# A change to a kernel

A Trainium2 kernel in Tile. Each change is traced through the code before it is run; then its result is given, and at the end why.

## The inputs

From the reference program:

~~~python
D_MODEL = 2048
BATCH = 1
SEQ = 256
DEPTH = 1
HY_WIDTH = D_MODEL // 2
ATT_WIDTH = D_MODEL - HY_WIDTH
HY_ORDER = 2
HY_SHORT = 3
HY_EMB = 33
HY_BANDS = (HY_EMB - 1) // 2
HY_FFN = 64
HY_DIRS = 2
HY_TARGET = 1e-2
HY_FAST_DECAY = 0.3
HY_SLOW_DECAY = 1.5
HEAD_DIM = 128
N_HEADS = ATT_WIDTH // HEAD_DIM
N_KV_HEADS = 2
Q_PER_KV = N_HEADS // N_KV_HEADS
KV_WIDTH = N_KV_HEADS * HEAD_DIM
ROPE_THETA = 10000.0
ROPE_AXIS_DIM = HEAD_DIM // 2
GRID_W = 64
Q_BLOCK = 128
IN_WIDTH = (HY_ORDER + 1) * HY_WIDTH + ATT_WIDTH + 2 * KV_WIDTH
N_EXPERTS = 16
EXPERT_FF = 1536
CAPACITY_FACTOR = 2
NORM_EPS = 1e-6
DN_ALPHA = (2 * DEPTH) ** 0.25
DN_BETA = (8 * DEPTH) ** -0.25
kernel_name = "hymba_hyena_gqa_axial_ec_moe_deepnorm"
~~~

The reference program's inputs, by name, type and shape:

~~~text
x: float32 [1, 256, 2048]
w_in: float32 [2048, 4608]
b_in: float32 [4608]
hy_conv_w: float32 [3, 3072]
hy_conv_b: float32 [3072]
hy_ffn_w1: float32 [33, 64]
hy_ffn_b1: float32 [64]
hy_sin_f1: float32 [64]
hy_ffn_w2: float32 [64, 64]
hy_ffn_b2: float32 [64]
hy_sin_f2: float32 [64]
hy_ffn_w3: float32 [64, 4096]
hy_decay: float32 [2, 2, 1024]
hy_skip: float32 [2, 1024]
q_norm: float32 [128]
k_norm: float32 [128]
g_hy: float32 [1024]
g_attn: float32 [1024]
w_out: float32 [2048, 2048]
ln1_g: float32 [2048]
ln1_b: float32 [2048]
w_router: float32 [2048, 16]
b_router: float32 [16]
w_gate: float32 [16, 2048, 1536]
w_up: float32 [16, 2048, 1536]
w_down: float32 [16, 1536, 2048]
ln2_g: float32 [2048]
ln2_b: float32 [2048]
~~~

## The kernel

This version passes the check below. Parts that the changes do not touch are left out, as marked.

~~~python
import math
from contextlib import ExitStack
import numpy as np
import concourse.bass as bass
import concourse.tile as tile
from concourse import mybir
F32 = mybir.dt.float32
FR = mybir.dt.float32r
AF = mybir.ActivationFunctionType
ALU = mybir.AluOpType
AX = mybir.AxisListType
D = 2048
L = 256
KD = D // 128
HW = 1024
NCT = HW // 128
NH = 8
E = 16
FF = 1536
CAP = 32
EPS = 1e-6
ALPHA = 2.0 ** 0.25
SLOT = 3072
# ... lines 24 to 29 stand in the diff
    tau = i + 0.5
    k = np.stack([i, 255 - i])
    th = 2.0 * math.pi * (k + 0.5) / 512.0
    ang = tau[:, None, None] * th[None]
    cf, sf = np.cos(ang), np.sin(ang)
    l = 2 * i[:, None] + np.arange(2)[None]
    al = l[:, :, None] * th[0][None, None]
    fc, fs = np.cos(al), np.sin(al)
    ic = np.cos(ang).transpose(2, 1, 0) / 256.0
    si = np.sin(ang).transpose(2, 1, 0) / 256.0
    f4 = np.float32
    inv = f4(1.0) / (f4(10000.0) ** (np.arange(0, 64, 2, dtype=f4) / f4(64)))
    tok = np.arange(L)
    rang = np.concatenate([(tok // 64).astype(f4)[:, None] * inv, (tok % 64).astype(f4)[:, None] * inv], 1)
    rc, rs = np.cos(rang), np.sin(rang)
    rc2 = np.concatenate([rc, rc], 1).reshape(2, 128, 128).transpose(1, 0, 2)
# ... lines 46 to 52 stand in the diff
    emb = np.concatenate([t[:, None], np.cos(f * w), -np.sin(f * w)], 1).astype(f4)
    embt = emb[l.T.reshape(-1)].T
    sel = np.zeros((128, 16), f4)
    for g in range(4):
        sel[32 * g + np.arange(16), np.arange(16)] = 1.0
    base = np.concatenate([np.eye(128, dtype=f4), sel, np.tile(np.arange(1, 33, dtype=f4), (128, 1)),
                           np.ones((128, 1), f4)], 1)
    return np.ascontiguousarray(mix), np.ascontiguousarray(embt), np.ascontiguousarray(base)
def layout(i):
# ... lines 62 to 68 left out
    dei = np.concatenate([np.arange(0, 128, 2), np.arange(1, 128, 2)])
    cols = []
    qo, ko, vo = 3 * HW, 3 * HW + 1024, 3 * HW + 1280
    cols += [ko + dei, ko + 128 + dei, vo + np.arange(128), vo + 128 + np.arange(128)]
# ... lines 73 to 79 stand in the diff
    hp = np.zeros((128, NCT, 18), np.float32)
    for j in range(3):
        s = slice(j * HW, (j + 1) * HW)
        hp[:, :, 5 * j] = n["b_in"][s].reshape(NCT, 128).T
# ... lines 84 to 90 left out
    wr = np.zeros((128, KD, 32), np.float32)
    wr[:, :, :E] = n["w_router"].reshape(KD, 128, E).transpose(1, 0, 2)
    o["par"] = c(np.concatenate([ln(n["ln1_g"]), ln(n["ln1_b"]), wr.reshape(128, -1),
                                 np.broadcast_to(n["b_router"], (128, E)), n["g_attn"].reshape(NH, 128).T,
                                 hp.reshape(128, -1)], 1))
    nrm = []
# ... lines 97 to 113 stand in the diff
         "w_gate", "w_up", "w_down", "rows"]
# ... lines 115 to 141 stand in the diff
    par = per.tile([128, 712], F32, name="par")
    ident = base[:, 0:128]
    sel = base[:, 128:144]
    iota = base[:, 144:176]
    ones = base[:, 176:177]
    g1, b1 = par[:, 0:16], par[:, 16:32]
    wr = par[:, 32:544].rearrange("p (k e) -> p k e", e=32)
    br = par[:, 544:560]
    g_att = par[:, 560:568]
    hp = par[:, 568:712].rearrange("p (c n) -> p c n", n=18)
    mh = per.tile([128, 8], F32, name="mh")
    V.memset(mh, -0.5)
# ... lines 154 to 217 stand in the diff
        for cst in PI2:
# ... lines 219 to 239 stand in the diff
    sqh = pb.tile([128, L], F32, name="sqh")
    rr = per.tile([128, 2, 2], F32, name="rr")
    kT = pa.tile([128, 2, L], F32, name="kT")
    vt = pa.tile([128, 2, 2, 128], F32, name="vt")
    rsq = pa.tile([128, 2, NH], F32, name="rsq")
# ... lines 245 to 252 stand in the diff
                k = 2 * kp + kk
                c = slice(kk * 384, (kk + 1) * 384)
                for t in range(2):
# ... lines 256 to 263 stand in the diff
        for t in range(2):
            if i < 2:
                vs = slice(256, 384) if i == 0 else slice(0, 128)
                V.tensor_tensor(vt[:, t, i, :], ps[t][:, vs], bq[:, vs], op=ALU.add)
            qs = slice(0, 256) if i == 0 else slice(128, 384) if i == 1 else slice(0, 384)
# ... lines 269 to 285 left out
        for t in range(2):
# ... lines 287 to 291 left out
            for z in range(2):
                V.tensor_tensor(tb[:, :n, z * 64:(z + 1) * 64], raw[:, t, :n, (1 - z) * 64:(2 - z) * 64],
                                tabs[:, m, 1, t, None, z * 64:(z + 1) * 64].to_broadcast([128, n, 64]),
                                op=ALU.mult)
            V.tensor_tensor(ta[:, :n], ta[:, :n], tb[:, :n], op=ALU.add)
            if m == 1:
# ... lines 298 to 304 stand in the diff
                dst = kT[:, j, :]
            else:
                dst = wk.tile([128, L], F32, name="qT", bufs=3)
                qts[heads[j]] = dst
            S.activation(dst, pt, AF.Copy)
            if m == 0:
                attend(heads[j])
# ... lines 312 to 318 stand in the diff
        V.tensor_reduce(st[:, :, 0], ps, axis=AX.X, op=ALU.max)
        V.tensor_tensor(st[:, :, 1], st[:, :, 0], nrsq[:, :, h], op=ALU.mult)
        p = wk.tile([128, 2, L], F32, name="p", bufs=1)
        for t in range(2):
            S.activation(p[:, t, :], ps[:, t, :], AF.Exp, bias=st[:, t, 1:2], scale=rsq[:, t, h:h + 1],
                         accum_out=st[:, t, 2:3])
# ... lines 325 to 337 stand in the diff
        V.scalar_tensor_tensor(mxl[:, 8 + h, :], po, g_att[:, h:h + 1], mxh[:, 8 + h, :].bitcast(F32),
                               op0=ALU.mult, op1=ALU.subtract)
        if h == 0:
            S.activation(sqa, po, AF.Square)
        else:
            sq = wk.tile([128, L], F32, name="sq", bufs=1)
# ... lines 344 to 370 stand in the diff
            V.tensor_tensor(gt[:, :, z, 0, :], od, ev, op=ALU.add)
            if z == 0:
                V.tensor_tensor(gt[:, :, z, 1, :], ev, od, op=ALU.subtract)
            else:
                V.tensor_tensor(gt[:, :, z, 1, :], od, ev, op=ALU.subtract)
        return gt
    def conv(u, gt, o, dcol):
# ... lines 378 to 389 stand in the diff
        t1 = wk.tile([128, 2, 2, 128], F32, name="t1", bufs=1)
        t2 = wk.tile([128, 2, 2, 128], F32, name="t2", bufs=1)
        V.tensor_tensor(t1, pu, gt[:, o], op=ALU.mult)
# ... lines 393 to 399 stand in the diff
        y = wk.tile([128, L], F32, name="y", bufs=1)
        V.scalar_tensor_tensor(y[:, 128:256], u[:, 128:256], dcol, pab[:, 0, :], op0=ALU.mult, op1=ALU.add)
        V.scalar_tensor_tensor(y[:, 0:128], u[:, 0:128], dcol, pab[:, 0, ::-1], op0=ALU.mult, op1=ALU.add)
# ... lines 403 to 413 stand in the diff
            for kk in range(2):
                k = 2 * kp + kk
                for j in range(3):
                    c = slice(kk * 384 + j * 128, kk * 384 + (j + 1) * 128)
                    o = os_[j]
                    T.matmul(o, h[:, c], xh[:, k, :], start=k == 0 and j != 1, stop=False, skip_group_check=True)
                    T.matmul(o, h[:, c], xl[:, k, :], start=False, stop=False, skip_group_check=True)
                    T.matmul(o, l[:, c], xh[:, k, :], start=False, stop=k == KD - 1, skip_group_check=True)
        us = []
        for j in range(3):
            pd = wk.tile([128, L + 2], F32, name="pd", bufs=2)
            G.memset(pd[:, 0:L + 2:L + 1], 0.0)
            cc = lambda m: hp[:, ct, 5 * j + m:5 * j + m + 1]
            S.activation(pd[:, 1:L + 1], os_[j], AF.Identity, bias=cc(0))
            u = wk.tile([128, L], F32, name=f"u{j}", bufs=2)
            S.activation(u, pd[:, 1:L + 1], AF.Identity, bias=cc(4), scale=cc(2))
# ... lines 430 to 435 stand in the diff
        V.tensor_tensor(us[2], us[2], y, op=ALU.mult)
        y = us[2]
        S.activation(mxh[:, ct, :], y, AF.Copy, scale=hp[:, ct, 17:18])
        V.scalar_tensor_tensor(mxl[:, ct, :], y, hp[:, ct, 17:18], mxh[:, ct, :].bitcast(F32),
                               op0=ALU.mult, op1=ALU.subtract)
        if ct == 0:
            G.tensor_tensor(sqh, y, y, op=ALU.mult)
        else:
            sq = wk.tile([128, L], F32, name="sqy", bufs=1)
# ... lines 445 to 484 stand in the diff
                    k = 8 * half + 2 * kp + kk
                    c = slice(kk * cn, (kk + 1) * cn)
                    first, last = kp + kk == 0, kp == 3 and kk == 1
                    for t in range(2):
# ... lines 489 to 575 stand in the diff
    def onehot(e0, n):
        for t in range(2):
# ... lines 578 to 694 stand in the diff
        s.close()
def kernel(**inputs):
    import concourse.bacc as _bacc
# ... lines 698 to 710 left out
~~~

## The check

Each version is built for the chip and then run in the instruction-level simulator with its race detector on. The run must end, and the outputs must be finite and agree with the reference within bounds. A version can fail by a data race, a semaphore race, a deadlock, NaN or inf, wrong values, a read of memory that it has not written, or a refusal by the build. The simulator fills memory that was never written with NaN and refuses most reads of bytes that still belong to an earlier tile. Tile gives a tile its slot at its first write; tiles of one tag take their slots in the order in which the code first writes them, while other ready work may be reordered; a deadlock over slots is found when the kernel is built.

## Change 1, to the kernel above

~~~diff
--- before.py
+++ after.py
@@ -24,6 +24,9 @@
 OUT_CHUNKS = [(0, 384), (384, 384), (768, 384), (1152, 384), (1536, 256), (1792, 256)]
 EG = 4
 MAGIC = 12582912.0
+RA, RB, RC_ = 3, 6, 2
+NSPLIT = 4
+WARM = 4
 PI2 = [6.28125, 0.0019350051879882812, 3.0199159819e-07]
 def constants():
     i = np.arange(128)
@@ -46,7 +49,7 @@
     rs2 = np.concatenate([-rs, rs], 1).reshape(2, 128, 128).transpose(1, 0, 2)
     t = np.linspace(0.0, 1.0, L, dtype=f4)
     nt = -t[l]
-    mix = [cf, sf, fc, fs, ic, si, rc2, rs2, nt]
+    mix = [cf, sf, fc, fs, ic, si, nt, rc2, rs2]
     mix = np.concatenate([m.reshape(128, -1).astype(f4) for m in mix], 1)
     w = f4(2.0 * math.pi) * np.arange(L, dtype=f4)[:, None] / f4(L)
     f = np.linspace(1e-4, 15, 16, dtype=f4)[None]
@@ -73,7 +76,7 @@
     cols += [qo + h * 128 + dei for h in range(NH)]
     qkv = np.concatenate(cols)
     hy = np.concatenate([j * HW + ct * 128 + np.arange(128) for ct in range(NCT) for j in range(3)])
-    perm = np.concatenate([qkv, hy])
+    perm = np.concatenate([hy, qkv])
     w = n["w_in"][:, perm].reshape(2, 8, 128, 12, 384)
     o["win"] = c(w.transpose(3, 0, 2, 1, 4).reshape(12, 2, 128, SLOT))
     o["bqkv"] = c(n["b_in"][qkv].reshape(1, 1536))
@@ -97,17 +100,19 @@
     for g in (n["q_norm"], n["k_norm"]):
         nrm += [g[0::2], g[1::2], g[1::2], g[0::2]]
     o["nrm"] = c(np.concatenate(nrm).reshape(1, 512))
-    o["ffn"] = c(np.concatenate([n["hy_ffn_w2"], n["hy_ffn_b1"][:, None], n["hy_sin_f1"][:, None],
-                                 n["hy_ffn_b2"][:, None], n["hy_sin_f2"][:, None]], 1))
+    ffn = np.concatenate([n["hy_ffn_w2"], n["hy_ffn_b1"][:, None], n["hy_sin_f1"][:, None],
+                          n["hy_ffn_b2"][:, None], n["hy_sin_f2"][:, None]], 1)
+    o["ffn"] = c(np.concatenate([ffn, ffn], 0))
     o["emb"] = c(np.concatenate([embt, n["hy_ffn_w1"]], 1))
-    o["w3"] = c(n["hy_ffn_w3"].reshape(64, 4, NCT, 128).transpose(2, 0, 1, 3).reshape(NCT, 64, 512))
+    w3 = n["hy_ffn_w3"].reshape(64, 4, NCT, 128).transpose(2, 0, 1, 3).reshape(NCT, 64, 512)
+    o["w3"] = c(np.concatenate([w3, w3], 1))
     o["dec"] = c(n["hy_decay"].reshape(4, NCT, 128).transpose(1, 0, 2).reshape(NCT, 1, 512))
     wo = n["w_out"].reshape(2, 8, 128, D)
     o["wo"] = c(np.concatenate([wo[:, :, :, a:a + b].transpose(0, 2, 1, 3).reshape(2, 128, 8 * b)
                                 for a, b in OUT_CHUNKS], 2))
     for k in ("w_gate", "w_up"):
         o[k] = c(n[k].reshape(E, 8, 2, 128, FF).transpose(0, 1, 3, 2, 4).reshape(E, 8, 128, SLOT))
-    o["w_down"] = c(n["w_down"].reshape(E, 4, 3, 128, 2, 1024).transpose(0, 4, 1, 3, 2, 5).reshape(E, 8, 128, SLOT))
+    o["w_down"] = c(n["w_down"].reshape(E, 12, 128, 8, 256).transpose(0, 3, 2, 1, 4).reshape(E, 8, 128, SLOT))
     o["rows"] = c(np.stack([n["ln1_g"], n["ln1_b"], n["ln2_g"], n["ln2_b"]]).reshape(1, 4 * D))
     return o
 ORDER = ["mixc", "base", "xt", "xr", "win", "bqkv", "par", "nrm", "ffn", "emb", "w3", "dec", "wo",
@@ -115,27 +120,27 @@
 def body(tc, a, out, upto=None):
     nc = tc.nc
     V, S, G, T, Q = nc.vector, nc.scalar, nc.gpsimd, nc.tensor, nc.sync
-    PSUM = bass.MemoryType.PSUM
     main = ExitStack()
     def bcast(ap, n, off=0):
         return bass.AP(tensor=ap.tensor, offset=ap.offset + off, ap=[[0, 128], [1, n]])
     per = main.enter_context(tc.tile_pool(name="per", bufs=1, side="left"))
-    ring_a = main.enter_context(tc.tile_pool(name="ra", bufs=3, side="left"))
+    ring_a = main.enter_context(tc.tile_pool(name="ra", bufs=RA, side="left"))
     s1b = ExitStack()
     pb = s1b.enter_context(tc.tile_pool(name="pb", bufs=1, side="left"))
     s1a = ExitStack()
     pa = s1a.enter_context(tc.tile_pool(name="pa", bufs=1, side="right"))
     wk = s1a.enter_context(tc.tile_pool(name="wk", bufs=2, side="right"))
-    sps = ExitStack()
-    ps_ip = sps.enter_context(tc.tile_pool(name="ps_ip", bufs=2, space=PSUM))
-    ps_f = sps.enter_context(tc.tile_pool(name="ps_f", bufs=1, space=PSUM))
-    ps_m = sps.enter_context(tc.tile_pool(name="ps_m", bufs=3, space=PSUM))
+    psum = main.enter_context(tc.tile_pool(name="psum", bufs=2, space=bass.MemoryType.PSUM))
     rings = [ring_a]
     state = {"n": 0}
     def slot():
         p = rings[state["n"] % len(rings)]
         state["n"] += 1
         return p.tile([128, SLOT], F32, name="w", tag="w")
+    def bank(shape, tag="m"):
+        return psum.tile(shape, F32, name=tag, tag=tag, bufs=4 if tag == "m" else 2)
+    def big(dt=F32):
+        return per.tile([128, 4096], dt, name="big", tag="big", bufs=2)
     def dump(t, cols):
         Q.dma_start(out.rearrange("b s d -> (b s) d")[:t.shape[0], :cols], t)
     base = per.tile([128, 177], F32, name="base")
@@ -154,64 +159,65 @@
     def rsqrt(o, v, shape):
         G.tensor_tensor(o, v, mh[:, 0:1].to_broadcast(shape) if len(shape) == 2 else
                         mh[:, None, 0:1].to_broadcast(shape), op=ALU.pow)
-    emb = pa.tile([33, 320], F32, name="emb")
-    Q.dma_start(emb, a["emb"])
-    ffn = pa.tile([64, 68], F32, name="ffn")
-    Q.dma_start(ffn, a["ffn"])
-    xh = pa.tile([128, KD, L], FR, name="xh")
-    xl = pa.tile([128, KD, L], FR, name="xl")
+    warm = wk.tile([128, 512], F32, name="warm", tag="dc", bufs=1)
+    G.memset(warm, 0.0)
+    pw = bank([128, 512])
+    for _ in range(WARM):
+        T.matmul(pw, warm[:, :128], warm, start=True, stop=True)
+    emb = wk.tile([33, 320], F32, name="emb", tag="w3", bufs=2)
+    ffn = pa.tile([128, 68], F32, name="ffn")
+    xh = big(FR).rearrange("p (k t) -> p k t", t=L)
+    xl = big(FR).rearrange("p (k t) -> p k t", t=L)
+    wt = {}
     def load_win(i):
-        ts = []
+        wt[i] = []
         for h in range(2):
             t = slot()
-            if i == 0:
-                for q in range(4):
-                    Q.dma_start(t[:, q * 768:(q + 1) * 768], a["win"][i, h, :, q * 768:(q + 1) * 768])
-            else:
-                Q.dma_start(t, a["win"][i, h])
-            ts.append(t)
-        return ts
+            Q.dma_start(t, a["win"][i, h])
+            wt[i].append(t)
     xs = [slot(), None]
-    wt = {}
-    def xload(h, q):
-        Q.dma_start(xs[h][:, q * 1024:(q + 1) * 1024],
-                    a["xt"][:, 8 * h + 4 * q:8 * h + 4 * q + 4, :].rearrange("p k t -> p (k t)"))
-        s = xs[h][:, q * 1024:(q + 1) * 1024]
-        k = 8 * h + 4 * q
-        dh = xh[:, k:k + 4, :].rearrange("p k t -> p (k t)")
+    def xload(h, q, n):
+        s = xs[h][:, q * 256:(q + n) * 256]
+        k = 8 * h + q
+        Q.dma_start(s, a["xt"][:, k:k + n, :].rearrange("p k t -> p (k t)"))
+        dh = xh[:, k:k + n, :].rearrange("p k t -> p (k t)")
         S.activation(dh, s, AF.Copy)
-        V.tensor_tensor(xl[:, k:k + 4, :].rearrange("p k t -> p (k t)"), s, dh.bitcast(F32), op=ALU.subtract)
-    xload(0, 0)
-    t0 = slot()
-    for q in range(4):
-        Q.dma_start(t0[:, q * 768:(q + 1) * 768], a["win"][0, 0, :, q * 768:(q + 1) * 768])
-        if q == 0:
-            xload(0, 1)
-    xs[1] = slot()
-    xload(1, 0)
-    xload(1, 1)
-    Q.dma_start(base, a["base"])
-    mixc = pa.tile([128, 2050], F32, name="mixc")
-    Q.dma_start(mixc, a["mixc"])
-    Q.dma_start(par, a["par"])
-    tab = lambda n: mixc[:, n * 256:(n + 1) * 256].rearrange("p (a b) -> p a b", a=2)
-    CF, SF, FC, FS, IC, IS, RC, RS = [tab(n) for n in range(8)]
-    NT = mixc[:, 2048:2050]
-    nrm = wk.tile([128, 512], F32, name="nrm", tag="w3", bufs=2)
-    Q.dma_start(nrm, bcast(a["nrm"], 512))
-    t1 = slot()
-    Q.dma_start(t1, a["win"][0, 1])
-    wt[0] = [t0, t1]
+        V.tensor_tensor(xl[:, k:k + n, :].rearrange("p k t -> p (k t)"), s, dh.bitcast(F32), op=ALU.subtract)
     def split(src, n):
-        h = pb.tile([128, 768], FR, name="sh", bufs=4)
-        l = pb.tile([128, 768], FR, name="sl", bufs=4)
+        h = pb.tile([128, 768], FR, name="sh", bufs=NSPLIT)
+        l = pb.tile([128, 768], FR, name="sl", bufs=NSPLIT)
         S.activation(h[:, :n], src, AF.Copy)
         V.tensor_tensor(l[:, :n], src, h[:, :n].bitcast(F32), op=ALU.subtract)
         return h, l
-    h2 = pa.tile([64, L], F32, name="h2")
+    w0 = [slot()]
+    def wpart(h, q, n):
+        Q.dma_start(w0[h][:, q * 768:(q + n) * 768], a["win"][0, h, :, q * 768:(q + n) * 768])
+    xload(0, 0, 2)
+    wpart(0, 0, 1)
+    xload(0, 2, 2)
+    wpart(0, 1, 1)
+    Q.dma_start(emb, a["emb"])
+    Q.dma_start(ffn, a["ffn"])
+    xload(0, 4, 4)
+    wpart(0, 2, 2)
+    xs[1] = slot()
+    xload(1, 0, 4)
+    w0.append(slot())
+    wpart(1, 0, 2)
+    xload(1, 4, 4)
+    wpart(1, 2, 2)
+    wt[0] = w0
+    Q.dma_start(par, a["par"])
+    Q.dma_start(base, a["base"])
+    mixc = pa.tile([128, 1538], F32, name="mixc")
+    Q.dma_start(mixc, a["mixc"][:, 0:1538])
+    tab = lambda n: mixc[:, n * 256:(n + 1) * 256].rearrange("p (a b) -> p a b", a=2)
+    CF, SF, FC, FS, IC, IS = [tab(n) for n in range(6)]
+    NT = mixc[:, 1536:1538]
+    h2 = pa.tile([128, 128], F32, name="h2")
     def sine(dst, ps, b, f):
-        t = wk.tile([64, L], F32, name="sa", tag="hw", bufs=2)
-        r = wk.tile([64, L], F32, name="sb", tag="hw", bufs=2)
+        t = wk.tile([128, 128], F32, name="sa", tag="hw", bufs=2)
+        r = wk.tile([128, 128], F32, name="sb", tag="hw", bufs=2)
         V.tensor_scalar(t, ps, b, f, op0=ALU.add, op1=ALU.mult)
         V.tensor_scalar(r, t, 1.0 / (2.0 * math.pi), MAGIC, op0=ALU.mult, op1=ALU.add)
         V.tensor_scalar(r, r, -MAGIC, None, op0=ALU.add)
@@ -219,21 +225,27 @@
             V.scalar_tensor_tensor(t, r, -cst, t, op0=ALU.mult, op1=ALU.add)
         V.tensor_scalar(t, t, 3.1415925, -3.1415925, op0=ALU.min, op1=ALU.max)
         S.activation(dst, t, AF.Sin)
-    p1 = ps_f.tile([64, L], F32, name="f", tag="f")
-    T.matmul(p1, emb[:, 256:320], emb[:, 0:256], start=True, stop=True)
-    h1 = wk.tile([64, L], F32, name="h1", tag="dc", bufs=1)
-    sine(h1, p1, ffn[:, 64:65], ffn[:, 65:66])
-    p2 = ps_f.tile([64, L], F32, name="f", tag="f")
-    T.matmul(p2, ffn[:, 0:64], h1, start=True, stop=True)
-    sine(h2, p2, ffn[:, 66:67], ffn[:, 67:68])
-    if upto == "h2":
-        dump(h2, 256)
-        return _close(s1a, s1b, sps, main)
+    def filter_mlp():
+        p1 = bank([128, 128])
+        for z in range(2):
+            T.matmul(p1[64 * z:64 * z + 64, :], emb[:, 256:320], emb[:, 128 * z:128 * z + 128], start=True, stop=True)
+        h1 = wk.tile([128, 128], F32, name="h1", tag="dc", bufs=1)
+        sine(h1, p1, ffn[:, 64:65], ffn[:, 65:66])
+        p2 = bank([128, 128])
+        for z in range(2):
+            zs = slice(64 * z, 64 * z + 64)
+            T.matmul(p2[zs, :], ffn[zs, 0:64], h1[zs, :], start=True, stop=True)
+        sine(h2, p2, ffn[:, 66:67], ffn[:, 67:68])
     tabs = pa.tile([128, 2, 2, 2, 128], F32, name="tabs")
-    for m in range(2):
-        for z, tb_ in enumerate((RC, RS)):
-            gsl = nrm[:, (2 * m + z) * 128:(2 * m + z + 1) * 128]
-            G.tensor_tensor(tabs[:, m, z], tb_, gsl[:, None, :].to_broadcast([128, 2, 128]), op=ALU.mult)
+    def rope_tables():
+        rcs = wk.tile([128, 2, 2, 128], F32, name="rcs", tag="t2", bufs=1)
+        Q.dma_start(rcs.rearrange("p z a b -> p (z a b)"), a["mixc"][:, 1538:2050])
+        nrm = wk.tile([128, 512], F32, name="nrm", tag="w3", bufs=2)
+        Q.dma_start(nrm, bcast(a["nrm"], 512))
+        for m in range(2):
+            for z, tb_ in enumerate((rcs[:, 0], rcs[:, 1])):
+                gsl = nrm[:, (2 * m + z) * 128:(2 * m + z + 1) * 128]
+                G.tensor_tensor(tabs[:, m, z], tb_, gsl[:, None, :].to_broadcast([128, 2, 128]), op=ALU.mult)
     mxh = pb.tile([128, KD, L], FR, name="mxh")
     mxl = pb.tile([128, KD, L], FR, name="mxl")
     sqa = pb.tile([128, L], F32, name="sqa")
@@ -245,8 +257,8 @@
     nrsq = pa.tile([128, 2, NH], F32, name="nrsq")
     qts = {}
     def qkv_slot(i):
-        ts = wt.pop(i)
-        ps = [ps_ip.tile([128, 512], F32, name=f"ip{t}", tag=f"ip{t}") for t in range(2)]
+        ts = wt.pop(NCT + i)
+        ps = [bank([128, 512], f"ip{t}") for t in range(2)]
         for kp in range(8):
             h, l = split(ts[kp // 4][:, (kp % 4) * 768:(kp % 4 + 1) * 768], 768)
             for kk in range(2):
@@ -256,8 +268,8 @@
                     ts_ = slice(t * 128, (t + 1) * 128)
                     o = ps[t][:, :384]
                     T.matmul(o, xh[:, k, ts_], h[:, c], start=k == 0, stop=False)
-                    T.matmul(o, xh[:, k, ts_], l[:, c], start=False, stop=False)
-                    T.matmul(o, xl[:, k, ts_], h[:, c], start=False, stop=k == KD - 1)
+                    T.matmul(o, xl[:, k, ts_], h[:, c], start=False, stop=False)
+                    T.matmul(o, xh[:, k, ts_], l[:, c], start=False, stop=k == KD - 1)
         bq = wk.tile([128, 384], F32, name="bq", bufs=1)
         Q.dma_start(bq, bcast(a["bqkv"], 384, i * 384))
         raw = wk.tile([128, 2, 3, 128], F32, name="raw", bufs=1)
@@ -298,7 +310,7 @@
                 for j in range(2):
                     V.tensor_scalar(ta[:, j], ta[:, j], r[:, t, j:j + 1], None, op0=ALU.mult)
         for j in range(n):
-            pt = ps_m.tile([128, L], F32, name="m", tag="m")
+            pt = bank([128, L])
             for t in range(2):
                 T.transpose(pt[:, t * 128:(t + 1) * 128], rot[t][:, j, :], ident)
             if m == 1:
@@ -312,7 +324,7 @@
     def attend(h):
         kv = h // 4
         qT = qts.pop(h)
-        ps = ps_m.tile([128, 2, L], F32, name="m", tag="m")
+        ps = bank([128, 2, L])
         for t in range(2):
             T.matmul(ps[:, t, :], qT[:, t * 128:(t + 1) * 128], kT[:, kv, :], start=True, stop=True)
         st = wk.tile([128, 2, 4], F32, name="st", bufs=2)
@@ -325,13 +337,13 @@
         V.reciprocal(st[:, :, 3], st[:, :, 2])
         for t in range(2):
             V.tensor_scalar(p[:, t, :], p[:, t, :], st[:, t, 3:4], None, op0=ALU.mult)
-        pt = ps_m.tile([128, 2, L], F32, name="m", tag="m")
+        pt = bank([128, 2, L])
         for kb in range(2):
             for t in range(2):
                 T.transpose(pt[:, kb, t * 128:(t + 1) * 128], p[:, t, kb * 128:(kb + 1) * 128], ident)
         pT = wk.tile([128, 2, L], F32, name="pT", bufs=1)
         S.activation(pT, pt, AF.Copy)
-        po = ps_m.tile([128, L], F32, name="m", tag="m")
+        po = bank([128, L])
         for kb in range(2):
             T.matmul(po, vt[:, kb, kv, :], pT[:, kb, :], start=kb == 0, stop=kb == 1)
         S.activation(mxh[:, 8 + h, :], po, AF.Copy, scale=g_att[:, h:h + 1])
@@ -344,27 +356,29 @@
             S.activation(sq, po, AF.Square)
             G.tensor_tensor(sqa, sqa, sq, op=ALU.add)
     def filters(ct):
-        w3 = wk.tile([64, 512], F32, name="w3", bufs=2)
+        w3 = wk.tile([128, 512], F32, name="w3", bufs=2)
         Q.dma_start(w3, a["w3"][ct])
         dc = wk.tile([128, 512], F32, name="dc", bufs=1)
         Q.dma_start(dc, bcast(a["dec"], 512, ct * 512))
         S.activation(dc, dc, AF.Abs)
         pm = wk.tile([128, 2, 2, L], F32, name="pm", bufs=1)
-        for par_ in range(2):
-            ph = ps_f.tile([128, 512], F32, name="f", tag="f")
-            T.matmul(ph, h2[:, par_ * 128:(par_ + 1) * 128], w3, start=True, stop=True)
+        ph = [bank([128, 512]) for _ in range(2)]
+        for z in range(2):
+            zs = slice(64 * z, 64 * z + 64)
+            T.matmul(ph[z], h2[zs, :], w3[zs, :], start=True, stop=True)
+        for z in range(2):
             hw = wk.tile([128, 512], F32, name="hw", bufs=2)
-            S.activation(hw, dc, AF.Exp, scale=NT[:, par_:par_ + 1])
-            V.tensor_tensor(hw, hw, ph, op=ALU.mult)
-            if par_ == 0:
+            S.activation(hw, dc, AF.Exp, scale=NT[:, z:z + 1])
+            V.tensor_tensor(hw, hw, ph[z], op=ALU.mult)
+            if z == 0:
                 G.memset(hw[0:1, 256:512], 0.0)
-            G.tensor_tensor(pm[:, 0, par_], hw[:, 0:256], hw[:, 256:512], op=ALU.add)
-            G.tensor_tensor(pm[:, 1, par_], hw[:, 0:256], hw[:, 256:512], op=ALU.subtract)
+            G.tensor_tensor(pm[:, 0, z], hw[:, 0:256], hw[:, 256:512], op=ALU.add)
+            G.tensor_tensor(pm[:, 1, z], hw[:, 0:256], hw[:, 256:512], op=ALU.subtract)
         gt = wk.tile([128, 2, 2, 2, 128], F32, name="gt", bufs=2)
         for z, tb_ in enumerate((FC, FS)):
-            pe = ps_f.tile([128, 2, L], F32, name="f", tag="f")
-            for par_ in range(2):
-                T.matmul(pe[:, par_, :], tb_[:, par_, :], pm[:, z, par_, :], start=True, stop=True)
+            pe = bank([128, 2, L])
+            for p_ in range(2):
+                T.matmul(pe[:, p_, :], tb_[:, p_, :], pm[:, z, p_, :], start=True, stop=True)
             ev = wk.tile([128, 2, 128], F32, name="ev", bufs=1)
             S.activation(ev.rearrange("p a b -> p (a b)"), pe[:, 0, :], AF.Copy)
             od = pe[:, 1, :].rearrange("p (a b) -> p a b", a=2)
@@ -378,12 +392,12 @@
         cs = wk.tile([128, 2, 128], F32, name="cs", bufs=2)
         V.tensor_tensor(cs[:, 0, :], u[:, 128:256], u[:, 127::-1], op=ALU.add)
         V.tensor_tensor(cs[:, 1, :], u[:, 128:256], u[:, 127::-1], op=ALU.subtract)
-        pt = ps_m.tile([128, 2, 128], F32, name="m", tag="m")
+        pt = bank([128, 2, 128])
         for z in range(2):
             T.transpose(pt[:, z, :], cs[:, z, :], ident)
         ct = wk.tile([128, 2, 128], F32, name="cst", bufs=2)
         S.activation(ct, pt, AF.Copy)
-        pu = ps_m.tile([128, 2, 2, 128], F32, name="m", tag="m")
+        pu = bank([128, 2, 2, 128])
         for z, tb_ in enumerate((CF, SF)):
             for kt in range(2):
                 T.matmul(pu[:, z, kt, :], tb_[:, kt, :], ct[:, z, :], start=True, stop=True)
@@ -393,7 +407,7 @@
         V.tensor_tensor(t2, pu, gt[:, o, ::-1], op=ALU.mult)
         V.tensor_tensor(t1[:, 0], t1[:, 0], t1[:, 1], op=ALU.subtract)
         G.tensor_tensor(t2[:, 0], t2[:, 0], t2[:, 1], op=ALU.add)
-        pab = ps_m.tile([128, 2, 128], F32, name="m", tag="m")
+        pab = bank([128, 2, 128])
         for z, (rq, tb_) in enumerate(((t1, IC), (t2, IS))):
             for kt in range(2):
                 T.matmul(pab[:, z, :], rq[:, 0, kt, :], tb_[:, kt, :], start=kt == 0, stop=kt == 1)
@@ -403,11 +417,10 @@
         V.tensor_tensor(y[:, 128:256], y[:, 128:256], pab[:, 1, :], op=ALU.add)
         V.tensor_tensor(y[:, 0:128], y[:, 0:128], pab[:, 1, ::-1], op=ALU.subtract)
         return y
-    def hy_slot(ct):
-        gt = filters(ct)
-        ts = wt.pop(4 + ct)
-        pA = ps_ip.tile([128, 2, L], F32, name="ip0", tag="ip0")
-        pB = ps_ip.tile([128, 512], F32, name="ip1", tag="ip1")
+    def hy_proj(ct):
+        ts = wt.pop(ct)
+        pA = bank([128, 2, L], "ip0")
+        pB = bank([128, 512], "ip1")
         os_ = [pA[:, 0, :], pA[:, 1, :], pB[:, :L]]
         for kp in range(8):
             h, l = split(ts[kp // 4][:, (kp % 4) * 768:(kp % 4 + 1) * 768], 768)
@@ -430,6 +443,8 @@
             V.scalar_tensor_tensor(u, pd[:, 0:L], cc(1), u, op0=ALU.mult, op1=ALU.add)
             V.scalar_tensor_tensor(u, pd[:, 2:L + 2], cc(3), u, op0=ALU.mult, op1=ALU.add)
             us.append(u)
+        return us
+    def hy_mix(ct, us, gt):
         z = conv(us[0], gt, 0, hp[:, ct, 15:16])
         V.tensor_tensor(us[1], us[1], z, op=ALU.mult)
         y = conv(us[1], gt, 1, hp[:, ct, 16:17])
@@ -445,40 +460,55 @@
             G.tensor_tensor(sq, y, y, op=ALU.mult)
             G.tensor_tensor(sqh, sqh, sq, op=ALU.add)
     def token_rms(sq, z):
-        pr = ps_m.tile([128, 2], F32, name="m", tag="m")
+        pr = bank([128, 2])
         for t in range(2):
             T.matmul(pr[:, t:t + 1], sq[:, t * 128:(t + 1) * 128], ones, start=True, stop=True)
         V.tensor_scalar(rr[:, z], pr, 1.0 / HW, EPS, op0=ALU.mult, op1=ALU.add)
         rsqrt(rr[:, z], rr[:, z], [128, 2])
+    for ct in range(NCT):
+        if ct:
+            load_win(ct)
+        us = hy_proj(ct)
+        if ct == 0:
+            filter_mlp()
+        gt = filters(ct)
+        hy_mix(ct, us, gt)
+    token_rms(sqh, 0)
     for i in range(4):
-        if i:
-            wt[i] = load_win(i)
+        load_win(NCT + i)
+        if i == 0:
+            rope_tables()
         qkv_slot(i)
     token_rms(sqa, 1)
-    for ct in range(NCT):
-        wt[4 + ct] = load_win(4 + ct)
-        hy_slot(ct)
-    token_rms(sqh, 0)
     if upto == "mix":
-        dump(mxh.rearrange("p a b -> p (a b)")[:, 0:2048].bitcast(F32), 2048)
-        Q.dma_start(out.rearrange("b s d -> (b s) d")[128:256, :], mxh.rearrange("p a b -> p (a b)")[:, 2048:4096].bitcast(F32))
-        return _close(s1a, s1b, sps, main)
+        s1a.close()
+        for z in range(2):
+            Q.dma_start(out.rearrange("b s d -> (b s) d")[128 * z:128 * z + 128, :],
+                        mxh.rearrange("p a b -> p (a b)")[:, z * 2048:(z + 1) * 2048].bitcast(F32))
+        return _close(s1b, main)
     s1a.close()
-    sps.close()
-    sps = ExitStack()
-    ps_o = sps.enter_context(tc.tile_pool(name="ps_o", bufs=2, space=PSUM))
-    ps_t = sps.enter_context(tc.tile_pool(name="ps_t", bufs=2, space=PSUM))
-    pr_ = main.enter_context(tc.tile_pool(name="pr", bufs=1, side="right"))
-    ring_b = main.enter_context(tc.tile_pool(name="rb", bufs=6, side="right"))
-    res = pr_.tile([128, 2, D], F32, name="res")
+    ring_b = main.enter_context(tc.tile_pool(name="rb", bufs=RB, side="right"))
+    res = big().rearrange("p (t d) -> p t d", t=2)
     Q.dma_start(res, a["xr"])
     for t in range(2):
         S.activation(res[:, t, :], res[:, t, :], AF.Copy, scale=ALPHA)
-    for half in (1, 0):
-        for c0, cn in OUT_CHUNKS:
+    gw = pb.tile([128, KD, 32], F32, name="gw")
+    V.tensor_tensor(gw, wr, g1[:, :, None].to_broadcast([128, KD, 32]), op=ALU.mult)
+    pc = bank([128, 2, E])
+    for k in range(KD):
+        T.matmul(pc[:, 0, :], ones.to_broadcast([128, 128]), gw[:, k, :E], start=k == 0, stop=k == KD - 1)
+    for k in range(KD):
+        T.matmul(pc[:, 1, :], b1[:, k:k + 1].to_broadcast([128, 128]), wr[:, k, :E], start=k == 0, stop=k == KD - 1)
+    rb = per.tile([128, 2, E], F32, name="rb")
+    V.tensor_copy(rb[:, 0, :], pc[:, 0, :])
+    V.tensor_tensor(rb[:, 1, :], pc[:, 1, :], br, op=ALU.add)
+    bs = per.tile([128, 2, 8, 6], F32, name="bs")
+    pl = None
+    for half in (0, 1):
+        for ci, (c0, cn) in enumerate(OUT_CHUNKS):
             t_ = slot()
             Q.dma_start(t_[:, :8 * cn], a["wo"][half, :, 8 * c0:8 * (c0 + cn)])
-            ps = [ps_o.tile([128, 512], F32, name=f"o{t}", tag=f"o{t}") for t in range(2)]
+            ps = [bank([128, 512], f"ip{t}") for t in range(2)]
             for kp in range(4):
                 h, l = split(t_[:, kp * 2 * cn:(kp + 1) * 2 * cn], 2 * cn)
                 for kk in range(2):
@@ -489,87 +519,86 @@
                         ts_ = slice(t * 128, (t + 1) * 128)
                         o = ps[t][:, :cn]
                         T.matmul(o, mxh[:, k, ts_], h[:, c], start=first, stop=False)
-                        T.matmul(o, mxh[:, k, ts_], l[:, c], start=False, stop=False)
-                        T.matmul(o, mxl[:, k, ts_], h[:, c], start=False, stop=last)
+                        T.matmul(o, mxl[:, k, ts_], h[:, c], start=False, stop=False)
+                        T.matmul(o, mxh[:, k, ts_], l[:, c], start=False, stop=last)
             for t in range(2):
                 rs_ = res[:, t, c0:c0 + cn]
                 V.scalar_tensor_tensor(rs_, ps[t][:, :cn], rr[:, half, t:t + 1], rs_, op0=ALU.mult, op1=ALU.add)
+            if half == 1:
+                if ci == 0:
+                    pl = bank([128, L])
+                for k in range(c0 // 128, (c0 + cn) // 128):
+                    pt = bank([128, L])
+                    for t in range(2):
+                        T.transpose(pt[:, t * 128:(t + 1) * 128], res[:, t, k * 128:(k + 1) * 128], ident)
+                    rt = pb.tile([128, L], F32, name="rt", bufs=2)
+                    S.activation(rt, pt, AF.Copy)
+                    T.matmul(pl[32 * (k % 4):32 * (k % 4) + 32, :], gw[:, k, :], rt, start=k < 4, stop=k >= KD - 4)
+                for q in range(c0 // 256, (c0 + cn) // 256):
+                    for t in range(2):
+                        V.bn_stats(bs[:, t, q, :], res[:, t, q * 256:(q + 1) * 256])
+    lt = pb.tile([128, L], F32, name="lt", tag="rt", bufs=2)
+    S.activation(lt, pl, AF.Copy)
     s1b.close()
-    rings.append(ring_b)
-    rings.append(ring_b)
     pm_ = main.enter_context(tc.tile_pool(name="pm", bufs=1, side="left"))
-    mw = main.enter_context(tc.tile_pool(name="mw", bufs=2, side="left"))
-    def layer_norm(t):
-        bs = mw.tile([128, 4, 6], F32, name="bs", bufs=2)
-        for q in range(4):
-            V.bn_stats(bs[:, q, :], res_of[0][:, t, q * 512:(q + 1) * 512])
-        mv = mw.tile([128, 4], F32, name="mv", bufs=2)
-        V.bn_aggr(mv[:, 0:2], bs)
+    ring_c = main.enter_context(tc.tile_pool(name="rc", bufs=RC_, side="left"))
+    rings[:] = [ring_b] * RB + [ring_c] * RC_ + [ring_a] * RA
+    state["n"] = 0
+    def moments(t):
+        mv = pm_.tile([128, 5], F32, name="mv", bufs=2)
+        V.bn_aggr(mv[:, 0:2], bs[:, t])
         V.tensor_scalar(mv[:, 2:3], mv[:, 1:2], EPS, None, op0=ALU.add)
         G.tensor_tensor(mv[:, 3:4], mv[:, 2:3], mh[:, 0:1], op=ALU.pow)
+        V.tensor_scalar(mv[:, 4:5], mv[:, 0:1], -1.0, None, op0=ALU.mult)
         return mv
-    res_of = [res]
-    xn = res
-    x1T = pm_.tile([128, KD, L], F32, name="x1T", tag="big")
-    for t in range(2):
-        mv = layer_norm(t)
-        V.tensor_scalar(xn[:, t, :], res[:, t, :], mv[:, 0:1], mv[:, 3:4], op0=ALU.subtract, op1=ALU.mult)
-    if upto == "xn":
-        Q.dma_start(out.rearrange("b (t p) d -> p (b t) d", p=128), xn)
-        return _close(sps, main)
-    for k in range(KD):
-        pt = ps_t.tile([128, L], F32, name="t", tag="t")
-        for t in range(2):
-            T.transpose(pt[:, t * 128:(t + 1) * 128], xn[:, t, k * 128:(k + 1) * 128], ident)
-        if k % 2:
-            S.activation(x1T[:, k, :], pt, AF.Identity, bias=b1[:, k:k + 1], scale=g1[:, k:k + 1])
-        else:
-            V.tensor_scalar(x1T[:, k, :], pt, g1[:, k:k + 1], b1[:, k:k + 1], op0=ALU.mult, op1=ALU.add)
-    pl = ps_o.tile([128, L], F32, name="o0", tag="o0")
-    for k in range(KD):
-        j = k % 4
-        T.matmul(pl[32 * j:32 * j + 32, :], wr[:, k, :], x1T[:, k, :], start=k < 4, stop=k >= KD - 4)
-    lt = mw.tile([128, L], F32, name="lt", bufs=1)
-    S.activation(lt, pl, AF.Copy)
-    pg = ps_o.tile([128, 2, E], F32, name="o1", tag="o1")
+    pg = bank([128, 2, E])
     for t in range(2):
         T.matmul(pg[:, t, :], lt[:, t * 128:(t + 1) * 128], sel, start=True, stop=True)
+    xn = res
     aff = pm_.tile([128, 2, E], F32, name="aff")
-    V.tensor_tensor(aff, pg, br[:, None, :].to_broadcast([128, 2, E]), op=ALU.add)
-    sm = mw.tile([128, 2, 3], F32, name="sm", bufs=1)
+    mvs = [moments(t) for t in range(2)]
+    for t in range(2):
+        mv = mvs[t]
+        V.scalar_tensor_tensor(aff[:, t], rb[:, 0], mv[:, 4:5], pg[:, t], op0=ALU.mult, op1=ALU.add)
+        V.scalar_tensor_tensor(aff[:, t], aff[:, t], mv[:, 3:4], rb[:, 1], op0=ALU.mult, op1=ALU.add)
+    sm = pm_.tile([128, 2, 3], F32, name="sm")
     V.tensor_reduce(sm[:, :, 0], aff, axis=AX.X, op=ALU.max)
     V.tensor_tensor(aff, aff, sm[:, :, 0:1].to_broadcast([128, 2, E]), op=ALU.subtract)
     S.activation(aff, aff, AF.Exp)
     V.tensor_reduce(sm[:, :, 1], aff, axis=AX.X, op=ALU.add)
     V.reciprocal(sm[:, :, 2], sm[:, :, 1])
     V.tensor_tensor(aff, aff, sm[:, :, 2:3].to_broadcast([128, 2, E]), op=ALU.mult)
-    pf = ps_o.tile([E, L], F32, name="o0", tag="o0")
+    for t in range(2):
+        mv = mvs[t]
+        nb = pm_.tile([128, 1], F32, name="nb", bufs=2)
+        G.tensor_tensor(nb, mv[:, 4:5], mv[:, 3:4], op=ALU.mult)
+        S.activation(xn[:, t, :], res[:, t, :], AF.Identity, bias=nb, scale=mv[:, 3:4])
+    pf = bank([E, L])
     for t in range(2):
         T.transpose(pf[:, t * 128:(t + 1) * 128], aff[:, t, :], ident)
-    at = mw.tile([E, L], F32, name="at", bufs=1)
-    wk_ = mw.tile([E, L], F32, name="wk_", bufs=1)
-    gtm = mw.tile([E, L], F32, name="gtm", bufs=1)
-    eqm = mw.tile([E, L], F32, name="eqm", bufs=1)
-    m8 = mw.tile([E, 32], F32, name="m8", bufs=1)
-    nq = mw.tile([E, 1], F32, name="nq", bufs=1)
-    V.tensor_copy(at, pf)
-    S.activation(wk_, at, AF.Copy)
+    at = pm_.tile([E, L], F32, name="at")
+    gtm = pm_.tile([E, L], F32, name="gtm")
+    eqm = pm_.tile([E, L], F32, name="eqm")
+    cg = pm_.tile([E, L], F32, name="cg")
+    ce = pm_.tile([E, L], F32, name="ce")
+    m8 = pm_.tile([E, 32], F32, name="m8")
+    nq = pm_.tile([E, 1], F32, name="nq")
+    src = pf
     for i in range(4):
-        V.max(m8[:, 8 * i:8 * i + 8], wk_)
+        V.max(m8[:, 8 * i:8 * i + 8], src)
         if i < 3:
-            V.match_replace(wk_, m8[:, 8 * i:8 * i + 8], wk_, -1.0)
-    V.tensor_scalar(gtm, at, m8[:, 31:32], None, op0=ALU.is_gt)
-    V.tensor_reduce(nq, gtm, axis=AX.X, op=ALU.add)
-    V.tensor_scalar(nq, nq, -1.0, float(CAP), op0=ALU.mult, op1=ALU.add)
-    V.tensor_scalar(eqm, at, m8[:, 31:32], None, op0=ALU.is_equal)
-    V.tensor_tensor_scan(wk_, eqm, eqm, 0.0, op0=ALU.add, op1=ALU.bypass)
-    V.scalar_tensor_tensor(eqm, wk_, nq, eqm, op0=ALU.is_le, op1=ALU.mult)
-    V.tensor_tensor(gtm, gtm, eqm, op=ALU.add)
-    V.tensor_tensor_scan(wk_, gtm, gtm, 0.0, op0=ALU.add, op1=ALU.bypass)
-    V.tensor_tensor(wk_, wk_, gtm, op=ALU.mult)
-    psl = ps_o.tile([128, 2, E], F32, name="o1", tag="o1")
+            V.match_replace(at, m8[:, 8 * i:8 * i + 8], src, -1.0)
+            src = at
+    V.tensor_scalar(gtm, pf, m8[:, 31:32], None, op0=ALU.is_gt, op1=ALU.add, accum_out=nq)
+    V.tensor_scalar(eqm, pf, m8[:, 31:32], None, op0=ALU.is_equal)
+    V.tensor_tensor_scan(cg, gtm, gtm, 0.0, op0=ALU.add, op1=ALU.bypass)
+    V.tensor_tensor_scan(ce, eqm, eqm, nq[:, 0:1], op0=ALU.add, op1=ALU.bypass)
+    G.tensor_tensor(cg, cg, gtm, op=ALU.mult)
+    V.tensor_tensor(ce, ce, eqm, op=ALU.mult)
+    V.tensor_tensor(cg, cg, ce, op=ALU.add)
+    psl = bank([128, 2, E])
     for t in range(2):
-        T.transpose(psl[:, t, :], wk_[:, t * 128:(t + 1) * 128], ident[:E, :E])
+        T.transpose(psl[:, t, :], cg[:, t * 128:(t + 1) * 128], ident[:E, :E])
     slt = pm_.tile([128, 2, E], F32, name="slt")
     V.tensor_copy(slt, psl)
     oh = pm_.tile([128, 2, E, CAP], F32, name="oh")
@@ -578,117 +607,126 @@
             V.tensor_tensor(oh[:, t, e0:e0 + n, :], iota[:, None, :].to_broadcast([128, n, CAP]),
                             slt[:, t, e0:e0 + n, None].to_broadcast([128, n, CAP]), op=ALU.is_equal)
     onehot(0, EG)
-    sps.close()
-    ps_gu = main.enter_context(tc.tile_pool(name="ps_gu", bufs=1, space=PSUM))
-    ps_tr = main.enter_context(tc.tile_pool(name="ps_tr", bufs=1, space=PSUM))
-    ps_y = main.enter_context(tc.tile_pool(name="ps_y", bufs=1, space=PSUM))
-    ps_s = main.enter_context(tc.tile_pool(name="ps_s", bufs=1, space=PSUM))
-    def gather(g):
-        xg = pm_.tile([128, KD, EG * CAP], F32, name="xg", bufs=1)
-        for k in range(KD):
-            pt = ps_s.tile([128, EG * CAP], F32, name=f"s{k % 4}", tag=f"s{k % 4}")
-            for t in range(2):
-                T.matmul(pt, xn[:, t, k * 128:(k + 1) * 128],
-                         oh[:, t, EG * g:EG * (g + 1), :].rearrange("p e c -> p (e c)"), start=t == 0, stop=t == 1)
-            if k % 2:
-                S.activation(xg[:, k, :], pt, AF.Identity, bias=b1[:, k:k + 1], scale=g1[:, k:k + 1])
-            else:
-                V.tensor_scalar(xg[:, k, :], pt, g1[:, k:k + 1], b1[:, k:k + 1], op0=ALU.mult, op1=ALU.add)
-        return xg
-    acc = pm_.tile([128, 2, D], F32, name="acc", tag="big")
+    xgs = {}
+    def gather(g, k):
+        if k == 0:
+            xgs[g] = pm_.tile([128, KD, EG * CAP], F32, name="xg", tag="xg", bufs=2)
+        xg = xgs[g]
+        pt = bank([128, EG * CAP])
+        for t in range(2):
+            T.matmul(pt, xn[:, t, k * 128:(k + 1) * 128],
+                     oh[:, t, EG * g:EG * (g + 1), :].rearrange("p e c -> p (e c)"), start=t == 0, stop=t == 1)
+        if k % 2:
+            S.activation(xg[:, k, :], pt, AF.Identity, bias=b1[:, k:k + 1], scale=g1[:, k:k + 1])
+        else:
+            V.tensor_scalar(xg[:, k, :], pt, g1[:, k:k + 1], b1[:, k:k + 1], op0=ALU.mult, op1=ALU.add)
+    acc = big().rearrange("p (t d) -> p t d", t=2)
+    def row_tiles(r0, fill):
+        rows = pm_.tile([64, D], F32, name="rows", tag="xg", bufs=2)
+        lead = pm_.tile([64, 128], F32, name="lead", bufs=1)
+        G.memset(lead, fill)
+        for z in range(2):
+            G.dma_start(rows[32 * z:32 * z + 1, :], a["rows"][:, (r0 + z) * D:(r0 + z + 1) * D])
+        def chunk(z, q, tag="m"):
+            p = bank([128, 512], tag)
+            zs = slice(32 * z, 32 * z + 1)
+            T.matmul(p, lead[zs, :], rows[zs, q * 512:(q + 1) * 512], start=True, stop=True)
+            return p
+        return chunk
     def init_acc():
-        al = mw.tile([1, 128], F32, name="al", bufs=1)
-        V.memset(al, ALPHA)
+        chunk = row_tiles(0, ALPHA)
         for q in range(4):
             cs = slice(q * 512, (q + 1) * 512)
-            pc = []
-            for z in range(2):
-                row = mw.tile([1, 512], F32, name="row", bufs=1)
-                Q.dma_start(row, a["rows"][:, z * D + q * 512:z * D + (q + 1) * 512])
-                p = ps_s.tile([128, 512], F32, name=f"s{z}", tag=f"s{z}")
-                T.matmul(p, al, row, start=True, stop=True)
-                pc.append(p)
+            p = chunk(0, q)
             for t in range(2):
-                V.tensor_tensor(acc[:, t, cs], xn[:, t, cs], pc[0], op=ALU.mult)
+                V.tensor_tensor(acc[:, t, cs], xn[:, t, cs], p, op=ALU.mult)
+            p = chunk(1, q)
             for t in range(2):
-                V.tensor_tensor(acc[:, t, cs], acc[:, t, cs], pc[1], op=ALU.add)
-    def expert(e, xg):
+                V.tensor_tensor(acc[:, t, cs], acc[:, t, cs], p, op=ALU.add)
+    def proj(e, nm, tag, pre=None):
+        xg = xgs[e // EG]
         c0 = (e % EG) * CAP
-        g4 = mw.tile([128, 2, 4, CAP], F32, name="g4", bufs=1)
-        pt = ps_tr.tile([128, L], F32, name="tr", tag="tr")
+        p = bank([128, 512], tag)
+        for s in range(8):
+            w = slot()
+            Q.dma_start(w, a[nm][e, s])
+            if pre:
+                pre(s)
+            for kk in range(2):
+                k = 2 * s + kk
+                for j in range(4):
+                    T.matmul(p[32 * j:32 * j + 32, :384], xg[:, k, c0:c0 + CAP],
+                             w[:, kk * FF + j * 384:kk * FF + (j + 1) * 384], start=k == 0, stop=k == KD - 1)
+        return p[:, :384]
+    def expert(e):
+        pre = None
+        if e == 0:
+            for k in range(4):
+                gather(0, k)
+            def pre(s):
+                for k in (2 * s + 4, 2 * s + 5):
+                    if k < KD:
+                        gather(0, k)
+        pg_ = proj(e, "w_gate", "ip0", pre)
+        h = pm_.tile([128, 384], F32, name="h", bufs=2)
+        S.activation(h, pg_, AF.Silu)
+        pu_ = proj(e, "w_up", "ip1")
+        V.tensor_tensor(h, h, pu_, op=ALU.mult)
+        g4 = pm_.tile([128, 2, 4, CAP], F32, name="g4", bufs=1)
+        pt = bank([128, L])
         for t in range(2):
             V.tensor_scalar(g4[:, t], oh[:, t, e, None, :].to_broadcast([128, 4, CAP]), aff[:, t, e:e + 1], None,
                             op0=ALU.mult)
             T.transpose(pt[:, t * 128:(t + 1) * 128], g4[:, t].rearrange("p q c -> p (q c)"), ident)
-        sc = mw.tile([128, L], F32, name="sc", bufs=2)
+        sc = pm_.tile([128, L], F32, name="sc", bufs=2)
         S.activation(sc, pt, AF.Copy)
-        pgu = []
-        for nm in ("w_gate", "w_up"):
-            p = ps_gu.tile([128, 384], F32, name=nm, tag=nm)
-            for s in range(8):
-                w = slot()
-                Q.dma_start(w, a[nm][e, s])
-                for kk in range(2):
-                    k = 2 * s + kk
-                    for j in range(4):
-                        T.matmul(p[32 * j:32 * j + 32, :], xg[:, k, c0:c0 + CAP],
-                                 w[:, kk * FF + j * 384:kk * FF + (j + 1) * 384], start=k == 0, stop=k == KD - 1)
-            pgu.append(p)
-        h = mw.tile([128, 384], F32, name="h", bufs=2)
-        S.activation(h, pgu[0], AF.Silu)
-        V.tensor_tensor(h, h, pgu[1], op=ALU.mult)
-        pt = ps_tr.tile([128, 3, 128], F32, name="tr", tag="tr")
+        if e == 0:
+            init_acc()
+            onehot(EG, E - EG)
+        pt = bank([128, 3, 128])
         for c in range(3):
             T.transpose(pt[:, c, :], h[:, c * 128:(c + 1) * 128], ident)
-        hT = mw.tile([128, 3, 128], F32, name="hT", bufs=2)
+        hT = pm_.tile([128, 3, 128], F32, name="hT", bufs=2)
         S.activation(hT, pt, AF.Copy)
-        for hf in range(2):
-            py = ps_y.tile([128, L], F32, name="y", tag="y")
-            for j in range(4):
-                w = slot()
-                Q.dma_start(w, a["w_down"][e, hf * 4 + j])
-                for c in range(3):
-                    for q in range(4):
-                        T.matmul(py[32 * q:32 * q + 32, :], hT[:, c, 32 * j:32 * j + 32],
-                                 w[:, c * 1024 + q * 256:c * 1024 + (q + 1) * 256],
-                                 start=j + c == 0, stop=j == 3 and c == 2)
-            ys = mw.tile([128, L], F32, name="ys", bufs=2)
+        for n in range(8):
+            py = bank([128, L])
+            w = slot()
+            Q.dma_start(w, a["w_down"][e, n])
+            for c in range(3):
+                for j in range(4):
+                    T.matmul(py[32 * j:32 * j + 32, :], hT[:, c, 32 * j:32 * j + 32],
+                             w[:, (3 * j + c) * 256:(3 * j + c + 1) * 256], start=c == 0, stop=c == 2)
+            ys = pm_.tile([128, L], F32, name="ys", bufs=2)
             S.activation(ys, py, AF.Copy)
+            po = bank([128, 2, L])
+            ds_ = slice(n * 256, (n + 1) * 256)
             for t in range(2):
-                pss = [ps_s.tile([128, L], F32, name=f"s{q}", tag=f"s{q}") for q in range(4)]
-                for q in range(4):
-                    qs = slice(32 * q, 32 * q + 32)
-                    T.matmul(pss[q], sc[qs, t * 128:(t + 1) * 128], ys[qs, :], start=True, stop=True)
-                for q in range(4):
-                    d0 = hf * 1024 + q * 256
-                    V.tensor_tensor(acc[:, t, d0:d0 + 256], acc[:, t, d0:d0 + 256], pss[q], op=ALU.add)
+                T.matmul(po[:, t, :], sc[:, t * 128:(t + 1) * 128], ys, start=True, stop=True)
+            V.tensor_tensor(acc[:, :, ds_], acc[:, :, ds_], po, op=ALU.add)
+            if e % EG == EG - 1 and e + 1 < E:
+                for k in (2 * n, 2 * n + 1):
+                    gather(e // EG + 1, k)
+            if e == n_exp - 1:
+                for t in range(2):
+                    V.bn_stats(bs[:, t, n, :], acc[:, t, ds_])
     n_exp = E if upto is None else int(upto)
-    xg = None
     for e in range(n_exp):
-        if e % EG == 0:
-            xg = gather(e // EG)
-        expert_first = e == 0
-        if expert_first:
-            init_acc()
-            onehot(EG, E - EG)
-        expert(e, xg)
-    on = mw.tile([1, 128], F32, name="al", bufs=1)
-    V.memset(on, 1.0)
+        expert(e)
+        if e == max(n_exp - 2, 0):
+            rowf = row_tiles(2, 1.0)
     gb = [slot(), slot()]
     for z in range(2):
         for q in range(4):
-            row = mw.tile([1, 512], F32, name="row", bufs=1)
-            Q.dma_start(row, a["rows"][:, (2 + z) * D + q * 512:(2 + z) * D + (q + 1) * 512])
-            p = ps_tr.tile([128, 512], F32, name="tr", tag="tr")
-            T.matmul(p, on, row, start=True, stop=True)
-            S.activation(gb[z][:, q * 512:(q + 1) * 512], p, AF.Copy)
-    res_of[0] = acc
+            S.activation(gb[z][:, q * 512:(q + 1) * 512], rowf(z, q, f"ip{q % 2}"), AF.Copy)
     for t in range(2):
-        mv = layer_norm(t)
-        V.tensor_scalar(acc[:, t, :], acc[:, t, :], mv[:, 0:1], mv[:, 3:4], op0=ALU.subtract, op1=ALU.mult)
-        V.tensor_tensor(acc[:, t, :], acc[:, t, :], gb[0][:, :D], op=ALU.mult)
-        V.tensor_tensor(acc[:, t, :], acc[:, t, :], gb[1][:, :D], op=ALU.add)
-        Q.dma_start(out.rearrange("b (t p) d -> p (b t) d", p=128)[:, t, :], acc[:, t, :])
+        mv = moments(t)
+        for q in range(2):
+            cs = slice(q * 1024, (q + 1) * 1024)
+            V.scalar_tensor_tensor(acc[:, t, cs], acc[:, t, cs], mv[:, 0:1], gb[0][:, cs],
+                                   op0=ALU.subtract, op1=ALU.mult)
+            V.scalar_tensor_tensor(acc[:, t, cs], acc[:, t, cs], mv[:, 3:4], gb[1][:, cs],
+                                   op0=ALU.mult, op1=ALU.add)
+            Q.dma_start(out.rearrange("b (t p) d -> p (b t) d", p=128)[:, t, cs], acc[:, t, cs])
     main.close()
 def _close(*st):
     for s in st:
~~~

### Trace

1. Hunks in order.
- Constants `RA, RB, RC_`, `NSPLIT`, `WARM`; `mix` puts `nt` before the rope tables; `perm` is hyena first.
- `ffn`, `w3` duplicated to 128 rows; `w_down` re-blocked.
- One PSUM pool: tag `m` 4 buffers, `ip0` and `ip1` 2 each. `xh`, `xl`, `res`, `acc` share tag `big`, 2 buffers.
- Warm-up matmuls, staged loads, packed filter MLP, deferred rope tables.
- `hy_proj`/`hy_mix` split; hyena runs before attention.
- Output projection gains router logits and `bn_stats`; `lt` is in `pb`.
- Rings become 6+2+3 slots; top-k reads `pf` in PSUM; gather, expert and final norm are rewritten.

2. Host layouts. Six tables of 256 give 1536, `nt` two more, so `mixc[:, 1536:1538]` is `nt` and `a["mixc"][:, 1538:2050]` is the two rope tables, in the order `p z a b`. `perm` gives hyena slots 0..7 and qkv slots 8..11; `wt.pop(ct)` and `wt.pop(NCT + i)` match, while `bqkv` is still indexed by `i * 384` over qkv. These agree.

3. PSUM count: 4 + 2 + 2 = 8 banks, each tile at most 512 fp32. Most live `m` tiles: in the output phase `pl` plus two `pt`; in `filters` two `ph` and a `pe`; in top-k `pf` with `psl`. No stretch needs five at once, so no slot cycle forms.

4. Ring start: `xs[0]`, `w0[0]`, `xs[1]` fill three slots; `w0[1]` is the fourth. It waits for `xs[0]`, whose last use, `xload(0, 4, 4)`, stands earlier. Tag `dc` is written in the order `warm`, `h1`, `dc`; `emb` takes a `w3` slot and is read in `filter_mlp` before `filters(1)` reuses it. `rcs` in tag `t2` follows all `conv` uses and has the same 2048 bytes. No wait points backwards.

5. MLP packing. `p1[64*z...]` uses one row position and two column halves. For `p2`, `ffn[zs, 0:64]` and `h1[zs, :]` start at partitions 0 and 64, so two row tiles write one bank. Can they collide? The Trainium skill's PSUM page measures row-tile collisions in one bank × quadrant, and that different quadrants are free for engine pairs; it also quotes a broader vendor warning that row tiles may not share a bank at the same time. Here z=0 writes quadrants 0-1 and z=1 quadrants 2-3. The measured case does not apply, but the broader warning leaves some risk. In `filters`, where both row tiles cover all quadrants, `ph[z]` has its own bank per z.

6. Values of the MLP: `emb` columns 0..127 and 128..255 are the two parities, so `h2` holds parity z on partitions 64z..64z+63, and `w3` is duplicated there. `ph[z]` is the earlier product.

7. Space, padded to 32 bytes. `per`: 736+2848+32+32768+32+128+384 = 36928. Ring a: 36864. `pb`: 24576+32768+2048+2048+2048 = 63488. With ring b, 73728, the output phase totals 211008, under about 208 KiB. Later: 36928 + 135168 + `pm`. `pm` is 64+128+32+64+5120+128+32+128+4096+16384+512+3072+1024+2048+3072+2048 = 37952; total 210048. Both fit. In the first phase fixed tiles grow by about 768 bytes; some `wk` tiles are in left-out lines, so that total cannot be formed.

8. `big`: first writes go `xh`, `xl`, `res`, `acc`. `res` needs `xh` or `xl` finished, both last read in `qkv_slot(3)`; `acc` takes the other buffer in `init_acc`. Order holds.

9. Output half order (0, 1): half 0 multiplies by `rr[:, 0]`, the hyena rms, half 1 by `rr[:, 1]`. Transposes and `bn_stats` run only after half 1 has added its chunk. Chunks 384 and 256 wide cover k = 0..15 and q = 0..7 where q ranges must not skip: chunk (0,384) gives q=0 only, range(0, 384//256 = 1); (384,384) gives range(1,3); (768,384) range(3,4); (1152,384) range(4,6); then 6 and 7. Chunk (384,384) ends at 768, so q=1 (256..511) and q=2 (512..767) are complete. All eight entries are written on final data.

10. Router: logits are rstd·(x·gw − mu·Σgw) + b·w + br. `rb[:,0]` is Σgw, `rb[:,1]` is b·w + `br`; `aff` is formed exactly so. `pl` quadrants start at k<4 and end at k≥12; `sel` adds the four.

11. Is `lt` read after its pool ends? `s1b.close()` stands before `T.matmul(pg[:, t, :], lt[...], sel, ...)`, while `pm_` and `ring_c` take over the bytes. `lt` is the 17th `rt` tile, so slot 0, near the end of `pb`; a weight DMA into `ring_c` could cover it. The release of a tile depends on all its accessors and is generated after tracing, so the DMA waits for that matmul. A refusal of use after close is not shown by any line; some risk remains.

12. Top-k: `V.max` and `match_replace` read `pf` first, then `at` in place; each takes one PSUM tensor. `nq` counts strictly greater entries; `ce` scans equals from `nq`, so ranks above 32 match no `iota` value. GpSimd's `cg*gtm` is SBUF only. Ranks are unique within 1..32.

13. Gather and experts. Expert 0 gathers k=0..3, then `pre(s)` adds 2s+4, 2s+5; step s needs 2s, 2s+1; s=5 gives 14, 15, s=6 none. Group 1 is gathered in expert 3, two k per n, after `onehot(EG, E - EG)`. Tag `xg` order: xg0, rows, xg1, xg2, xg3, final rows; the final rows at e=14 take xg2's buffer, idle since expert 11. Only partitions 0 and 32 of `rows` are read, and both are loaded.

14. Down projection: host index 3j+c is FF block j·384 + c·128, and `hT[:, c, 32j:...]` holds it. `py` quadrant j is a partial sum; `sc` repeats the gates over four quadrants, so the K=128 product into `po` sums them. c=0 starts each quadrant once.

15. Final norm: (acc − mu)·g, then ·rstd + b. `bs` was rewritten by expert 15 in n = 0..7, and `mv` reuses two idle buffers.

16. Weighing: nothing certain was found. The riskiest new access is the read of `lt` after `s1b.close()`, closed by the release that counts every accessor; next the diagonal `p2` row tiles, closed by disjoint quadrants; last the unseen first-phase space. The forecast is a pass.

Verdict before the run: it passes the check (chance of passing: 66 in 100).

### Result

The version passed the check.

## Why change 1 passed

A near version read memory that it had not written, or went out of bounds:

~~~text
RuntimeError: Attempt to read data for sbuf tensor bs_3583 (id: 544) accessed memory that's partially uninitialized
~~~

From that version to this one:

~~~diff
--- before.py
+++ after.py
@@ -535,5 +535,5 @@
                     S.activation(rt, pt, AF.Copy)
                     T.matmul(pl[32 * (k % 4):32 * (k % 4) + 32, :], gw[:, k, :], rt, start=k < 4, stop=k >= KD - 4)
-                for q in range((c0 + 255) // 256 if ci else 0, (c0 + cn) // 256):
+                for q in range(c0 // 256, (c0 + cn) // 256):
                     for t in range(2):
                         V.bn_stats(bs[:, t, q, :], res[:, t, q * 256:(q + 1) * 256])
~~~

The easiest break is coverage of `bs[:, t, q, :]`. `V.bn_aggr(mv[:, 0:2], bs[:, t])` reads all eight entries, but they are written piecemeal, in the loop over `OUT_CHUNKS`, whose starts 384 and 1152 are not multiples of 256. The line that holds is `for q in range(c0 // 256, (c0 + cn) // 256):`. Rounding the start down gives q = 0; 1, 2; 3; 4, 5; 6; 7. Each block is taken by the chunk that finishes it: q=1 (columns 256 to 511) waits for chunk (384, 384), and in half 1 the statistics follow that chunk's last addition to `res`.

The near version began at `(c0 + 255) // 256 if ci else 0`. At 384 that is 639 // 256 = 2, and at 1152 it is 1407 // 256 = 5, so q=1 and q=4 were never written for either t. `bs` then reached `bn_aggr` with two of eight entries empty, matching the message "sbuf tensor bs_3583 ... partially uninitialized". The message names the tensor, not the reader; `bn_aggr` is the likely reader, being the first read of `bs` in the code. The rule, that unwritten memory may as a rule not be read, comes from the checker and the message.

The trace in hindsight. The forecast was right. Step 9 decided it: its ranges, range(0, 1), range(1,3), range(3,4), range(4,6), then 6 and 7, recount correctly and cover all eight entries. 

The sums of 211008 and 210048 bytes recount. The pass settles for the build and simulator the doubts over `lt` read after `s1b.close()`, the first-phase space and the four `m` banks. It does not settle what the chip does with the two row tiles of `p2` in one bank (not run on a chip). Step 7's first phase rested on left-out lines; step 11's slot and its place in `pb` were guesses. Step 16 ranked `lt` first, though the near version's fault lay in step 9's range.

To carry over. When fixed-size blocks are written from inside a loop over unequal chunks, list the block indices for every chunk and check that each entry later read is written once, by the chunk that completes it; here rounding the start up drops blocks that straddle a chunk boundary.
